# A change to a kernel

A Trainium2 kernel in raw Bass. Each change is traced through the code before it is run; then its result is given, and at the end why.

## The inputs

From the reference program:

~~~python
D_MODEL = 1024
BATCH = 1
SEQ = 256
DEPTH = 2
CTX_LEN = 256
GRID_W = 64
EPS = 1e-6
FOURIER_GROUPS = 4
FOURIER_GD = 64
FOURIER_W = FOURIER_GROUPS * FOURIER_GD
ATT_HEADS = 8
ATT_KV_HEADS = 2
ATT_GROUP = ATT_HEADS // ATT_KV_HEADS
HEAD_DIM = 64
ATT_W = ATT_HEADS * HEAD_DIM
ATT_KV_W = ATT_KV_HEADS * HEAD_DIM
HG_HEADS = 4
HG_DK = 64
HG_DV = 64
HG_W = HG_HEADS * HG_DK
MIX_W = FOURIER_W + ATT_W + HG_W
OFF_FOURIER = 0
OFF_Q = OFF_FOURIER + FOURIER_W
OFF_K = OFF_Q + ATT_W
OFF_V = OFF_K + ATT_KV_W
OFF_FF = OFF_V + ATT_KV_W
OFF_FB = OFF_FF + HG_W
OFF_I = OFF_FB + HG_W
OFF_HQ = OFF_I + HG_W
OFF_G = OFF_HQ + HG_W
PROJ_W = OFF_G + HG_W
D_FF = -(-8 * D_MODEL // (3 * 256)) * 256
ROPE_THETA = 10000.0
Q_BLOCK = 128
HG_CHUNK = 64
N_MIXERS = 2
A_Q_HEADS = 16
A_KV_HEADS = 4
A_HALF_WINDOW = 128
B_GROUPS = ((128, 1), (512, 4), (2048, 16))
B_Q_HEADS = 8
B_KV_HEADS = 2
D_FF_2 = -(-8 * D_MODEL // (3 * 256)) * 256
A_OUT = A_Q_HEADS * HEAD_DIM
RMS_EPS = 1e-6
def setup_inputs(seed=0):
    out = dict(first_inputs(seed))
    for name, value in second_inputs(seed + 1).items():
        if name != "x":
            out[name + "_2"] = value
    return out
def setup_inputs(seed=0):
    import zlib
    import numpy as np
    out = dict(_drawn_inputs(seed))
    spreads = {}
    factors = {'q_norm': 8.0,
     'k_norm': 8.0,
     'hg_norm': 7.557,
     'final_norm': 2.717,
     'norm_mix_2': 4.686,
     'a_sink_2': 64.0,
     'norm_ffn_2': 3.371}
    for name, (base, spread) in spreads.items():
        noise = np.random.default_rng([zlib.crc32(name.encode()), seed]).standard_normal(out[name].shape)
        drawn = base * np.exp(spread * noise) if base else spread * noise
        out[name] = jnp.asarray(drawn.astype(out[name].dtype))
    for name, factor in factors.items():
        out[name] = (out[name] * factor).astype(out[name].dtype)
    return out
~~~

## The kernel

This version passes the check below. Parts that the changes do not touch are left out, as marked.

~~~python
from contextlib import ExitStack
import numpy as np
import concourse.bass as bass
from concourse import mybir
P = 128
F32 = mybir.dt.float32
F32R = mybir.dt.float32r
U8 = mybir.dt.uint8
ALU = mybir.AluOpType
ACT = mybir.ActivationFunctionType
AX = mybir.AxisListType
D = 1024
KD = D // P
N = 256
DH = 64
FF = 2816
NF = FF // P
# ... lines 18 to 21 left out
RAW = 4
HIGH = 3
# ... lines 24 to 26 left out
ADA = 24
# ... lines 28 to 41 left out
    masks.insert(0, np.eye(P, dtype=np.float32))
# ... lines 43 to 54 left out
def fourier_tables():
    t = 2 * np.pi * (np.outer(np.arange(N), np.arange(N)) % N) / N
    cs = np.concatenate([np.cos(t), np.sin(t)], 1).astype(np.float32).reshape(2, P, 2 * N).transpose(1, 0, 2)
    t = 2 * np.pi * (np.outer(np.arange(DH), np.arange(DH)) % DH) / DH
    cols = [np.kron(np.eye(2), f / 128.0).astype(np.float32) for f in (np.cos(t), -np.sin(t))]
    return np.ascontiguousarray(cs), np.ascontiguousarray(np.stack(cols, 1))
# ... lines 61 to 68 left out
def tables():
    sums, tails, masks = level_matrices()
    cos, sin = rope_tables()
    cs, cols = fourier_tables()
    return {"t_sums": sums, "t_tails": tails, "t_masks": masks, "t_cos": cos, "t_sin": sin, "t_cs": cs,
            "t_cols": cols, "t_dist": distance_tables(), "t_ident": np.eye(P, dtype=np.float32)}
def tiles_of(layer, stage):
    if stage == "mix":
        return (0, 1, 2, 3) if layer < 2 else (0, 1)
    return (0, 1, 2, 3) if layer == 0 else (0, 1)
def conds_of(layer, chunk=0):
    if layer >= 2:
        return (2,)
    return (0, 1) if layer == 0 or chunk < 8 else (0,)
# ... lines 83 to 90 left out
def proj_jobs(layer):
    return [(j, t) for j, (a, b) in enumerate(col_groups(layer)) for t in tiles_of(layer, "mix") if cols_of(layer, t, a, b)]
# ... lines 93 to 100 left out
def out_loads(l):
    return [(8, 256)] * 4 if l < 3 else [(4, 512)] * 2
def load_plan():
    out = []
    for l in range(4):
        out += [("win", l, j) for j in range(len(col_groups(l)))]
        out += [("wo", l, j) for j in range(len(out_loads(l)))]
        for half in range(halves(l)):
            out += [("gu", l, f) for f in hidden_tiles(l, half)]
            out += [("dn", l, half, h, c) for h in range(2) for c in range(len(down_chunks(l, half)))]
    return out
def ada_plan():
    out = {}
# ... lines 114 to 125 stand in the diff
        for t in tiles_of(l, "ffn"):
            s = (0, 1, 2, 3) if t < 2 else (2, 3)
            for h in range(8):
                kv = h // 4
                out.append(dict(t=t, h=h, og=(t, 0), oc=h, keys=[(h // 2, kv, s[0] * P, len(s) * P, 0)], half=h % 2,
                                vals=[(i, OFF_V + DH * kv) for i in s], bias=None, size=len(s) * P))
    elif l == 2:
        for t in X_TILES:
            for h in range(16):
                out.append(dict(t=t, h=h, og=(t, h // 8), oc=h % 8, keys=[(h // 2, h // 4, 0, N, 0)], half=h % 2,
                                vals=[(i, 1280 + DH * (h // 4)) for i in X_TILES], bias=[(0, slopes(16)[h])], size=N))
    else:
        for t in X_TILES:
            for h in range(8):
                kv = h // 4
                out.append(dict(t=t, h=h, og=(t, 0), oc=h, half=h % 2, size=3 * N,
                                keys=[((8 * g + h) // 2, 2 * g + kv, 0, N, g * N) for g in range(3)],
# ... lines 143 to 163 left out
def half_buffer_last(l, s, p, q):
    steps = [s2 for s2, _, _, out in scan_steps(l) if out]
    n = 4 * steps.index(s) + 2 * p + q - 3
    return None if n < 0 else (steps[n // 4], (n % 4) // 2, n % 2)
class Counts:
    def __init__(self, nc, ctx, first=None):
        self.nc, self.ctx, self.first = nc, ctx, first
        self.sems, self.count, self.at = {}, {}, {}
        self.banks, self.tenants = {}, []
    def sem(self, name):
        if name not in self.sems:
            self.sems[name] = self.ctx.enter_context(self.nc.semaphore(name))
        return self.sems[name]
    def made(self, name, *key, by=1):
        self.count[name] = self.count.get(name, 0) + by
        self.at[(name, *key)] = self.count[name]
        return self.sem(name), by
    def upto(self, name, *key):
        return self.sem(name), self.first.at[(name, *key)] if self.first else 1
    def drained(self, *key):
        if not self.first:
            return self.sem("drained_act"), 1
# ... lines 186 to 189 left out
def block_kernel(nc, io, first=None):
    ctx = ExitStack()
    with ctx:
        count = Counts(nc, ctx, first)
        made, upto, drained = count.made, count.upto, count.drained
        base = [-(-nc.sbuf_base // 32) * 32]
        def place(name, offset, shape, dt=F32):
            return nc.alloc_sbuf_tensor_at(name, shape, dt, offset=offset)
        def sb(name, shape, dt=F32):
            offset = base[0]
            n = int(np.prod(shape[1:])) * (1 if dt == U8 else 4)
            base[0] += -(-n // 32) * 32
            return place(name, offset, shape, dt)
        X = sb("X", [P, 4, D])
        HTH = sb("HTH", [P, KD, 512], F32R)
        a1 = base[0]
        A1 = sb("A1", [P, NF * 512])
        a2 = base[0]
        A2 = sb("A2", [P, 11264])
# ... lines 209 to 216 left out
        raw_at = base[0]
        raw = sb("raw", [P, RAW, SLOT])
        wlow = place("wlow", raw_at, [P, RAW, SLOT], F32R)
        whigh = sb("whigh", [P, HIGH, SLOT], F32R)
        dist_at = base[0]
        SUMS = sb("SUMS", [P, 2, 8 * P], F32R)
        DIST = place("DIST", dist_at, [P, 4, 2, N])
        TAILS = sb("TAILS", [P, 2, P], F32R)
        tb_masks = sb("tb_masks", [P, 2, 8, P], U8)
        tb_cols = sb("tb_cols", [P, 2, P])
        tb_cos = sb("tb_cos", [P, 2, DH])
        tb_sin = sb("tb_sin", [P, 2, DH])
        ident = sb("ident", [P, P])
        ones = sb("ones", [P, P])
        lb = sb("lb", [P, 2, 256])
        grow = sb("grow", [P, 2, D])
        cond = sb("cond", [P, 3, 8])
        condt = sb("condt", [P, 2, 24])
        modc = sb("modc", [P, 2, 48, 2])
        scl = sb("scl", [P, 2, 8])
        gcol = sb("gcol", [P, 4, 8])
        ms = sb("ms", [P, 16])
        lnm = sb("lnm", [P, 16])
        rs = sb("rs", [P, 16])
        nw = sb("nw", [P, 16])
        nmax = sb("nmax", [P, 2, 16])
        lsum = sb("lsum", [P, 2, 16])
# ... lines 244 to 250 stand in the diff
        G10 = A1[:, 9728:10368].rearrange("p (h c) -> p h c", h=10)
        GROW3 = A1[:, 10368:10560].rearrange("p (h c) -> p h c", h=3)
# ... lines 253 to 263 stand in the diff
        KT = [cut(3072, 1536).rearrange("p (k c) -> p k c", c=512 if l < 2 else 256) for l in range(4)]
        SB = cut(4608, 1536).rearrange("p (b c) -> p b c", b=2)
        PB = cut(6144, 1536).rearrange("p (b c) -> p b c", b=2)
        PT = cut(7680, 1536).rearrange("p (b c) -> p b c", b=2)
        KDUP = cut(9216, 768)
        QN, QM = cut(9984, 640), cut(10624, 640)
        QR = cut(4608, 640)
        HW = cut(0, 2304).rearrange("p (b j c) -> p b j c", b=2, j=9)
        QW = cut(2304, 3072).rearrange("p (b j h c) -> p b j h c", b=3, j=4, h=2)
        KW = cut(5376, 2048).rearrange("p (b j c) -> p b j c", b=2, j=8)
        AS = cut(7424, 1024).rearrange("p (d h c) -> p d h c", d=2, h=4)
        QP = cut(8448, 256).rearrange("p (b c) -> p b c", b=2)
        KT2 = cut(8704, 256).rearrange("p (k c) -> p k c", k=2)
        LF, HE, HS, SF = cut(8960, 256), cut(9216, 256), cut(9472, 256), cut(9728, 256)
        ST = cut(9984, 512).rearrange("p (d k c) -> p d k c", d=2, k=2)
        KS, HK = cut(10496, 256), cut(10752, 256)
# ... lines 280 to 283 left out
        bank = [ctx.enter_context(nc.psum_tensor(f"bank{b}", [P, 512], F32)) for b in range(NBANKS + 2)]
# ... lines 285 to 287 left out
        loads = load_plan()
        index = {key: n for n, key in enumerate(loads)}
        ada_by = ada_plan()
        def load_size(key):
            kind, l = key[:2]
            if kind == "dn":
                return 512 * len(down_chunks(l, key[2])[key[4]])
            return SLOT
        def raw_slot(key):
            return raw[:, index[key] % RAW, 0:load_size(key)]
        def parts(key):
            n = index[key]
            return whigh[:, n % HIGH, 0:load_size(key)], wlow[:, n % RAW, 0:load_size(key)]
        def last_use(key):
            kind, l = key[:2]
            if kind == "win":
                t = [t for j, t in proj_jobs(l) if j == key[2]][-1]
                return upto("product", "u", l, key[2], t)
            if kind == "wo":
                return upto("product", "x1", l, key[2], tiles_of(l, "ffn")[-1])
            if kind == "gu":
                return upto("product", "up", l, key[2])
            if key[4] < len(down_chunks(l, key[2])) - 1:
                return upto("down_part", *key[1:])
            return upto("product", "x2", l, key[2], key[3], tiles_of(l, "ffn")[-1])
        def stage_done(l, st):
            if st == "mix":
# ... lines 315 to 320 stand in the diff
            return w, b
        block = ctx.enter_context(nc.Block())
        @block.sync
        def _(sp):
            for name, dst, src in (
                ("cond_in", cond[:, 0, :], io["c"][0].rearrange("(p k) -> p k", k=8)),
# ... lines 327 to 348 stand in the diff
                    w = (io["w_in"][l] if l < 2 else io["a_w_in_2"][0] if l == 2 else io["b_w_in_2"][0])
                    a, b = col_groups(l)[key[2]]
                    sp.dma_start(to.rearrange("p (k c) -> p k c", k=KD), rows(w, 0, KD)[:, :, a:b]) \
                        .then_inc(*made(sem, key, by=16))
                elif kind == "wo":
                    w = (io["w_out"][l] if l < 2 else io["a_w_out_2"][0] if l == 2 else io["b_w_out_2"][0])
                    k, c = out_loads(l)[key[2]]
                    sp.dma_start(to.rearrange("p (k c) -> p k c", k=k), rows(w, 0, k)[:, :, c * key[2]:c * key[2] + c]) \
                        .then_inc(*made(sem, key, by=16))
                elif kind == "gu":
                    dst = to.rearrange("p (g k c) -> p g k c", g=2, k=KD)
                    if l < 2:
                        g, u = io["w_gate"][l], io["w_up"][l]
                    else:
                        g, u = io["ffn_w_in_2"][l - 2][:, 0:FF], io["ffn_w_in_2"][l - 2][:, FF:2 * FF]
                    for i, w in enumerate((g, u)):
                        sp.dma_start(dst[:, i], rows(w, 0, KD)[:, :, P * key[2]:P * key[2] + P]) \
                            .then_inc(*made(sem, key, by=16))
                else:
                    w = io["w_down"][l] if l < 2 else io["ffn_w_out_2"][l - 2]
                    f = down_chunks(l, key[2])[key[4]]
                    h = key[3]
                    sp.dma_start(to.rearrange("p (k c) -> p k c", k=len(f)),
                                 rows(w, f[0], len(f))[:, :, 512 * h:512 * h + 512]).then_inc(*made(sem, key, by=16))
            sp.wait_ge(*upto("final", 3))
            sp.dma_start(io["out"][0].rearrange("(t p) d -> p t d", p=P), X[:, 0:2, :]).then_inc(*made("out_written", by=16))
            sp.wait_ge(*upto("out_written"))
        @block.gpsimd
        def _(pool):
            nc.gpsimd.memset(ones[:, :], 1.0).then_inc(*made("ones_set"))
            with nc.allow_non_contiguous_dma(reason="eight gains to a partition"):
                for i in range(2):
# ... lines 381 to 399 stand in the diff
                    pool.wait_ge(*upto("norm_low", l, "mix", tiles_of(l, "mix")[-1], 1))
                    pool.dma_start(TCS, io["t_cs"]).then_inc(*made("gains_in", l, by=16))
                    pool.dma_start(W4, io["w_four"][l].rearrange("(k p) c -> p k c", p=P)).then_inc(*made("gains_in", l, by=16))
                    for i, g in enumerate((io["q_norm"][l], io["k_norm"][l], io["hg_norm"][l])):
                        pool.dma_start(GROW3[:, i, :], g.partition_broadcast(P)).then_inc(*made("gains_in", l, by=16))
                    if l == 1:
                        for d in range(2):
                            pool.dma_start(LOGIT[:, d], io["hg_lb_logits"][d].partition_broadcast(P)) \
                                .then_inc(*made("logits_in", by=16))
                if l == 1:
# ... lines 410 to 419 stand in the diff
                    pool.dma_start(grow[:, 0, :], g.partition_broadcast(P)).then_inc(*made("final_gain_in", l, by=16))
        @block.tensor
        def _(pe):
            tenants = []
            def open_bank(*key):
                b = len(tenants) % NBANKS
# ... lines 426 to 430 left out
            def mm(out, lhsT, rhs, start, stop):
                return nc.tensor.matmul(out, lhsT, rhs, start=start, stop=stop, skip_group_check=True)
            def mm3(out, left, right, first, last):
                (lh, ll), (rh, rl) = left, right
                mm(out, lh, rh, first, False)
                mm(out, lh, rl, False, False)
                return mm(out, ll, rh, False, last)
            def need_parts(key):
                pe.wait_ge(*upto("split_low", key))
            def turn(out, in_):
                k = in_.shape[0]
# ... lines 442 to 457 stand in the diff
                    pe.wait_ge(*upto("normed", l, st, t))
                    for b in range(2):
                        ps = open_bank("h", l, st, t, b)
                        for i in range(4):
                            last = turn(ps[:, P * i:P * i + P], XN[:, t % 2, P * (4 * b + i):P * (4 * b + i) + P])
                        last.then_inc(*made("product", "h", l, st, t, b))
            def h_ready(l, st):
                for t in tiles_of(l, st):
# ... lines 466 to 468 left out
            def beside(key):
                for c in waiting:
                    modulation(*c)
                waiting[:] = ada_by.get(key, [])
            def project(l):
                h_ready(l, "mix")
                for j, (a, b) in enumerate(col_groups(l)):
# ... lines 476 to 478 left out
                    for t in [t for j2, t in proj_jobs(l) if j2 == j]:
                        ps = open_bank("u", l, j, t)
                        r = slice(P * t, P * t + P)
# ... lines 482 to 490 left out
            def fourier(l, g):
# ... lines 492 to 494 left out
                if g == 0:
                    pe.wait_ge(*upto("tables_in"))
                    pe.wait_ge(*upto("gains_in", l))
                for d in range(2):
                    ps = open_bank("fa", l, g, d)
                    for k in range(2):
                        last = mm(ps[:, :], U[:, tt[k], P * d:P * d + P], TCS[:, k, :], k == 0, k == 1)
                    last.then_inc(*made("product", "fa", l, g, d))
                ps = open_bank("fy", l, g)
                for d in range(2):
                    pe.wait_ge(*drained("fa", l, g, d))
                    for k in range(2):
                        last = mm(ps[:, N * d:N * d + N], tb_cols[:, k, :], FA[:, d, N * k:N * k + N], k == 0, k == 1)
                last.then_inc(*made("product", "fy", l, g))
            def fourier_out(l, g):
                pe.wait_ge(*drained("fy", l, g))
                ps = open_bank("ff", l, g)
                for c in range(2):
                    for k in range(2):
                        last = mm(ps[:, N * c:N * c + N], W4[:, k, P * c:P * c + P], U[:, 2 * g + k, 0:256], k == 0, k == 1)
                last.then_inc(*made("product", "ff", l, g))
            def head_turns(l):
                for t in tiles_of(l, "mix"):
# ... lines 518 to 521 left out
                    src = QN_of(l, t)
# ... lines 523 to 534 left out
                for t in tiles_of(l, "mix"):
# ... lines 536 to 659 left out
            def gate_rows(l, st):
                for i in range(2 if l == 0 else 1):
                    for h in range(2):
                        pe.wait_ge(*upto("diagonal", l, st, i, h))
                        ps = open_bank("g", l, st, i, h)
                        mm(ps[:, :], ones[:, :], DIAG, True, True).then_inc(*made("product", "g", l, st, i, h))
# ... lines 666 to 750 left out
        def _(act):
# ... lines 752 to 756 left out
            def inverse_root(*key, n):
# ... lines 758 to 760 left out
                nc.scalar.activation(rs[:, 0:n], lnm[:, 0:n], ACT.Exp, scale=-0.5).then_inc(*made("root_guess", *key))
            def made_now(name):
                return count.sem(name), count.count[name]
            def split(n):
                if n < len(loads):
                    act.wait_ge(*upto(f"weights{n % RAW}", loads[n]))
                    if n >= HIGH:
                        act.wait_ge(*last_use(loads[n - HIGH]))
                    nc.scalar.activation(parts(loads[n])[0], raw_slot(loads[n]), ACT.Copy).then_inc(*made("split_high", loads[n]))
            waiting = []
            def beside(key):
                for c in waiting:
                    modulation(*c)
                waiting[:] = ada_by.get(key, [])
            def modulation(l, j):
                ps = take("mod", l, j)
                nc_ = len(conds_of(l, j))
                nc.scalar.activation(modc[:, l % 2, 2 * j:2 * j + 2, 0:nc_],
                                     ps[:, 0:4].rearrange("p (c i) -> p c i", i=2)[:, :, 0:nc_], ACT.Copy) \
                    .then_inc(*made("drained_act", "mod", l, j))
            def squares(l, st, tiles):
                for n, t in enumerate(tiles):
                    if st == "mix" and l == 0:
                        act.wait_ge(*upto("x_in"))
                    elif st == "mix" and l == 2:
                        act.wait_ge(*upto("final", 1))
                    elif st == "ffn":
                        act.wait_ge(*drained(*stage_done(l, "mix")))
                    else:
                        m = l if st == "final" else l - 1
                        act.wait_ge(*drained(*stage_done(m, "ffn")))
                    if n >= 2:
                        act.wait_ge(*upto("squared", l, st, tiles[n - 2]))
                    nc.scalar.activation(XN[:, t % 2, :], X[:, t, :], ACT.Square, accum_out=lsum[:, 0, t:t + 1]) \
                        .then_inc(*made("squared", l, st, t))
                inverse_root(l, st, n=len(tiles))
            def norm_take(l, st):
                act.wait_ge(*upto("scales", l, st))
                base = 0 if st == "mix" else 24
                for t in tiles_of(l, st):
# ... lines 801 to 804 left out
                    for k in range(4):
                        last = nc.scalar.activation(G[:, 0, P * k:P * k + P], ps[:, P * k:P * k + P], ACT.Identity,
                                                    scale=scl[:, i, k:k + 1], bias=modc[:, l % 2, base + k, i:i + 1])
# ... lines 808 to 833 left out
                for t in tiles_of(l, "mix"):
# ... lines 835 to 848 left out
            def attention(l):
                units = attention_units(l)
                groups = out_groups(l)
                def probs(n):
# ... lines 853 to 858 left out
                    src = SB[:, n % 2, 0:u["size"]] if u["bias"] else psum("sc", l, n, 0)[:, 0:u["size"]]
# ... lines 860 to 884 left out
            def recurrence(l):
                steps = scan_steps(l)
                def gates(n):
                    s, t, d, has_out = steps[n]
                    act.wait_ge(*upto("gate_in", l, s))
                    nc.scalar.activation(HE, HS, ACT.Exp, scale=-1.0).then_inc(*made("gate_exp", l, s))
# ... lines 891 to 898 left out
                for n, (s, t, d, has_out) in enumerate(steps):
                    if has_out:
# ... lines 901 to 907 left out
                        for p in range(2):
                            for b in range(2):
                                ps = take("e", l, s, p, b)
                                nc.scalar.activation(HW[:, p, 1 + 4 * b:5 + 4 * b, :],
                                                     ps[:, :].rearrange("p (j c) -> p j c", j=4), ACT.Exp) \
                                    .then_inc(*made("drained_act", "e", l, s, p, b))
                    if s < 6:
                        ps = take("sf", l, s)
                        nc.scalar.activation(SF, ps[:, 0:256], ACT.Exp)
                        nc.scalar.activation(TOT[:, s % 2, :], ps[:, 256:258], ACT.Exp).then_inc(*made("drained_act", "sf", l, s))
                    if n + 1 < len(steps):
                        gates(n + 1)
                for t in tiles_of(l, "ffn"):
# ... lines 921 to 923 left out
                    nc.scalar.activation(HE, U[:, t, OFF_G:OFF_G + 256], ACT.Exp, scale=-1.0).then_inc(*made("silu_exp", l, t))
            def mixed_turns(l):
                for t in tiles_of(l, "ffn"):
# ... lines 927 to 932 left out
            def gate_rows(l, st):
                for i in range(2 if l == 0 else 1):
                    for h in range(2):
                        ps = take("g", l, st, i, h)
                        if st == "ffn":
                            act.wait_ge(*drained(*stage_done(l, "mix")))
                        nc.scalar.activation(grow[:, i, 512 * h:512 * h + 512], ps[:, :], ACT.Copy) \
                            .then_inc(*made("drained_act", "g", l, st, i, h))
            def project_out(l):
                for j in range(len(out_loads(l))):
                    split(index[("wo", l, j)] + HIGH)
            def feed_forward(l):
                n = P * len(tiles_of(l, "ffn"))
                ath, atl = hidden[halves(l)]
                for half in range(halves(l)):
                    fs = hidden_tiles(l, half)
                    def high(f):
                        act.wait_ge(*drained("up", l, f))
                        if f == fs[0] and half:
                            act.wait_ge(*last_use(("dn", l, 0, 1, len(down_chunks(l, 0)) - 1)))
                        nc.scalar.activation(ath[:, f - fs[0], 0:n], G[:, f % 2, 0:n], ACT.Copy).then_inc(*made("hidden_high", l, f))
                    for f in fs:
# ... lines 955 to 960 left out
                        split(index[("gu", l, f)] + HIGH)
                        beside(("gu", l, f))
                    high(fs[-1])
                    for h in range(2):
                        for c in range(len(down_chunks(l, half))):
                            key = ("dn", l, half, h, c)
# ... lines 967 to 986 stand in the diff
                    if l == 1:
                        act.wait_ge(*upto("logits_less"))
                        nc.scalar.activation(LOGIT, LOGIT, ACT.Exp).then_inc(*made("logits_exp"))
                    for g in range(2 if l == 0 else 1):
                        fourier(l, g)
                head_turns(l)
# ... lines 993 to 998 left out
                gate_rows(l, "mix")
                project_out(l)
                gate_rows(l, "ffn")
                squares(l, "ffn", tiles_of(l, "ffn"))
                norm_take(l, "ffn")
                feed_forward(l)
                if l in (1, 3):
                    squares(l, "final", X_TILES)
        @block.vector
        def _(dve):
            V = nc.vector
            def link(ins):
                ins.then_inc(*made("dve_link"))
                dve.wait_ge(count.sem("dve_link"), count.count["dve_link"])
            def take(*key):
                dve.wait_ge(*upto("product", *key))
                return psum(*key)
            def as_float(ap):
                return ap.bitcast(F32)
            def split(n):
                if n < len(loads):
                    dve.wait_ge(*upto("split_high", loads[n]))
# ... lines 1021 to 1031 stand in the diff
                    if i < len(cs) - 1:
                        continue
                link(last)
                for k in range(1, 8):
                    for i in range(len(cs)):
                        a = ACC[:, n % 2, i, :]
                        last = V.scalar_tensor_tensor(out=a, in0=w[:, k, :], scalar=cond[:, cs[i], k:k + 1], in1=a,
                                                      op0=ALU.mult, op1=ALU.add)
                    if k < 7:
                        link(last)
                last.then_inc(*made("ada_sum", l, j))
# ... lines 1043 to 1055 left out
            def scales(l, st):
                base = 8 if st == "mix" else 32
                n = len(conds_of(l, 0 if st == "mix" else 16))
                for j in range(8) if st == "mix" else range(8, ADA):
                    dve.wait_ge(*drained("mod", l, j))
                src = modc[:, l % 2, base:base + 8, 0:n].rearrange("p k i -> p i k")
                if l < 2:
                    V.tensor_scalar(scl[:, 0:n, :], src, 1.0, None, ALU.add).then_inc(*made("scales", l, st))
                else:
                    dve.wait_ge(*upto("gains2_in"))
                    link(V.tensor_scalar(scl[:, 0:n, :], src, 1.0, None, ALU.add))
                    V.tensor_tensor(scl[:, 0, :], scl[:, 0, :], gcol[:, 2 * (l - 2) + (st == "ffn"), :], ALU.mult) \
                        .then_inc(*made("scales", l, st))
            last_norm = [None]
            def norm(l, st):
                tiles = tiles_of(l, st)
                if st == "ffn":
# ... lines 1073 to 1085 stand in the diff
            def norm_take(l, st, t):
                base = 0 if st == "mix" else 24
                i = cond_of_tile(t) if l < 2 else 0
                ps = take("h", l, st, t, 1)
                if last_norm[0]:
                    dve.wait_ge(*upto("norm_low", *last_norm[0], 1))
                last_norm[0] = (l, st, t)
                for k in range(4):
                    last = V.tensor_scalar(G[:, 1, P * k:P * k + P], ps[:, P * k:P * k + P], scl[:, i, 4 + k:5 + k],
                                           modc[:, l % 2, base + 4 + k, i:i + 1], ALU.mult, ALU.add)
                last.then_inc(*made("drained_dve", "h", l, st, t, 1))
                for b in range(2):
                    dve.wait_ge(*upto("norm_high", l, st, t, b))
                    r = slice(P * t, P * t + P)
                    V.tensor_tensor(HTL[:, 4 * b:4 * b + 4, r], G[:, b, :].rearrange("p (k c) -> p k c", k=4),
                                    as_float(HTH[:, 4 * b:4 * b + 4, r]), ALU.subtract).then_inc(*made("norm_low", l, st, t, b))
            def project(l):
                for j in range(len(col_groups(l))):
                    split(index[("win", l, j)] + HIGH)
                    for c in ada_by.get(("win", l, j), []):
                        ada_sum(*c)
            def project_out(l):
                for j, (_, n) in enumerate(out_loads(l)):
                    for t in tiles_of(l, "ffn"):
                        i = cond_of_tile(t) if l < 2 else 0
                        dve.wait_ge(*drained("g", l, "mix", i, n * j // 512))
                        ps = take("x1", l, j, t)
                        link(V.tensor_tensor(ps[:, 0:n], ps[:, 0:n], grow[:, i, n * j:n * j + n], ALU.mult))
                        x = X[:, t, n * j:n * j + n]
                        V.tensor_tensor(x, ps[:, 0:n], x, ALU.add).then_inc(*made("drained_dve", "x1", l, j, t))
                    split(index[("wo", l, j)] + HIGH)
# ... lines 1117 to 1128 left out
            def mixed_turns(l):
                for t in tiles_of(l, "ffn"):
                    for b, (k0, cols) in enumerate(mix_banks(l)):
                        n = len(cols)
                        dve.wait_ge(*upto("mixed_high", "m", l, t, b))
                        r = slice(P * t, P * t + P)
                        V.tensor_tensor(HTL[:, k0:k0 + n, r], psum("m", l, t, b)[:, 0:P * n].rearrange("p (k c) -> p k c", k=n),
                                        as_float(HTH[:, k0:k0 + n, r]), ALU.subtract).then_inc(*made("drained_dve", "m", l, t, b))
            def gains(l):
# ... lines 1138 to 1140 left out
                if l == 0:
                    dve.wait_ge(*upto("tables_in"))
# ... lines 1143 to 1152 left out
                tiles = tiles_of(l, "mix")
# ... lines 1154 to 1158 left out
                            dve.wait_ge(*upto("product", "kT", l, tiles[n - 1], 4 * ((nk - 1) // 4)))
# ... lines 1160 to 1168 left out
                        dve.wait_ge(*upto("product", "kT", l, tiles[n - 1], 0))
# ... lines 1170 to 1255 left out
            def recurrence(l):
# ... lines 1257 to 1287 left out
                for n, (s, t, d, has_out) in enumerate(steps):
# ... lines 1289 to 1343 left out
                    if s < 6:
                        ps = take("su", l, s)
                        for p in range(2):
                            for hh in range(2):
                                r = slice(DH * hh, DH * hh + DH)
# ... lines 1349 to 1354 left out
                for t in tiles_of(l, "ffn"):
# ... lines 1356 to 1361 left out
                    link(V.tensor_reduce(nw[:, 0:4], hs4, AX.X, ALU.add))
# ... lines 1363 to 1377 left out
            def gate_rows(l, st):
                base = 16 if st == "mix" else 40
                for i in range(2 if l == 0 else 1):
                    for h in range(2):
                        if h or i:
                            dve.wait_ge(*upto("product", "g", l, st, i if h else i - 1, 1 - h))
                        elif st == "ffn":
                            dve.wait_ge(*upto("product", "g", l, "mix", 1 if l == 0 else 0, 1))
                        for c in range(4):
                            k = base + 4 * h + c
                            last = V.tensor_scalar(DIAG[:, c, :], ident[:, :], modc[:, l % 2, k, i:i + 1], None, ALU.mult)
                        last.then_inc(*made("diagonal", l, st, i, h))
            def feed_forward(l):
                n = P * len(tiles_of(l, "ffn"))
                ath, atl = hidden[halves(l)]
                for half in range(halves(l)):
# ... lines 1394 to 1396 left out
                        V.tensor_tensor(atl[:, f - fs[0], 0:n], G[:, f % 2, 0:n], as_float(ath[:, f - fs[0], 0:n]), ALU.subtract) \
                            .then_inc(*made("hidden", l, f))
                    for f in fs:
                        ps = take("up", l, f)
                        dve.wait_ge(*drained("gate", l, f))
                        V.tensor_tensor(G[:, f % 2, 0:n], ps[:, 0:n], G[:, f % 2, 0:n], ALU.mult) \
# ... lines 1403 to 1418 stand in the diff
                            ps = take("x2", l, half, h, t)
                            link(V.tensor_tensor(ps[:, :], ps[:, :], grow[:, i, 512 * h:512 * h + 512], ALU.mult))
                            x = X[:, t, 512 * h:512 * h + 512]
                            V.tensor_tensor(x, ps[:, :], x, ALU.add).then_inc(*made("drained_dve", "x2", l, half, h, t))
            dve.wait_ge(*upto("ident_in"))
            dve.wait_ge(*upto("cond_exp"))
# ... lines 1425 to 1435 stand in the diff
                if l < 2:
                    gains(l)
                    for g in range(2 if l == 0 else 1):
                        fourier(l, g)
                heads(l)
                attention(l)
# ... lines 1442 to 1446 left out
                gate_rows(l, "mix")
# ... lines 1448 to 1451 left out
                if l in (1, 3):
                    row_norms(l, "final", X_TILES)
                    dve.wait_ge(*upto("final_gain_in", l))
                    for t in X_TILES:
                        last = V.scalar_tensor_tensor(out=X[:, t, :], in0=X[:, t, :], scalar=rs[:, t:t + 1],
# ... lines 1457 to 1459 left out
_INS = ["x", "c", "ctx", "c_ctx", "w_ada", "b_ada", "w_in", "w_four", "q_norm", "k_norm", "hg_lb_logits", "hg_norm",
        "w_out", "w_gate", "w_up", "w_down", "final_norm", "c_2", "ada_w_2", "ada_b_2", "norm_mix_2", "norm_ffn_2",
        "ffn_w_in_2", "ffn_w_out_2", "a_w_in_2", "a_w_out_2", "a_sink_2", "b_w_in_2", "b_w_out_2", "final_norm_2"]
def kernel(**inputs):
# ... lines 1464 to 1467 left out
    arrays.update({f"in_{n}": a for n, a in consts.items()})
    counts = None
    for _ in range(2):
        nc = bacc.Bacc("TRN2", target_bir_lowering=False, num_devices=1)
        io = {n[3:]: nc.dram_tensor(n, a.shape, mybir.dt.from_np(a.dtype), kind="ExternalInput").ap()
              for n, a in arrays.items()}
        io["out"] = nc.dram_tensor("out_0", (1, N, D), F32, kind="ExternalOutput").ap()
        counts = block_kernel(nc, io, counts)
    r = run(nc, [arrays], core_ids=[0])
    return r.results[0]["out_0"]
~~~

## The check

Each version is built for the chip and then run in the instruction-level simulator with its race detector on. The run must end, and the outputs must be finite and agree with the reference within bounds. A version can fail by a data race, a semaphore race, a deadlock, NaN or inf, wrong values, a read of memory that it has not written, or a refusal by the build. The simulator fills memory that was never written with NaN and refuses most reads of bytes that still belong to an earlier tile. The race detector takes semaphore waits and drains, with what follows from them, as order. Queue order serves between TensorE's matmuls and transposes, except in the row-tile case below; on another engine it does not order a compute instruction's write after an earlier compute instruction's read, whatever the distance. It also counts as data races, when nothing orders them, two engines on one PSUM bank and 32-partition quadrant, reads included; two matmuls from different row tiles of one tiling mode into one bank and quadrant; and two Pool instructions in which different Q7 cores both read or both write the same 16 partitions, the cores being counted from each operand's start partition. A wait on an engine's compute instruction covers its earlier compute instructions. Most reads of SBUF or PSUM bytes last written under another tensor's name are refused, padding included.

## Change 1, to the kernel above

~~~diff
--- before.py
+++ after.py
@@ -114,12 +114,12 @@
     for j in range(8):
         out[("win", 0, j)] = [(0, 8 + 2 * j), (0, 9 + 2 * j)]
     for l in range(3):
-        todo = [(l + 1, j) for j in range(ADA)]
-        for key in load_plan():
-            if key[1] == l and (key[0] == "dn" or (key[0] == "gu" and (key[2] % 2 == 1 or key[2] == 0))) and todo:
-                out[key] = [todo.pop(0)]
-        assert not todo
+        keys = [key for key in load_plan() if key[1] == l and key[0] in ("gu", "dn")][1:-1]
+        for j in range(ADA):
+            out[keys[j * len(keys) // ADA]] = [(l + 1, j)]
     return out
+def on_tensor_engine(l, j):
+    return l == 0 and (j < 8 or j % 2 == 1)
 def attention_units(l):
     out = []
     if l < 2:
@@ -244,7 +244,10 @@
         sinkn = sb("sinkn", [P, 16])
         sinke = sb("sinke", [P, 2, 16])
         rinv = sb("rinv", [P, 8])
+        ACC = sb("ACC", [P, 2, 2, 256])
+        BIAS = sb("BIAS", [P, 256])
         TOT = sb("TOT", [P, 2, 2])
+        assert base[0] <= 229344
         U = A1[:, 0:9216].rearrange("p (t c) -> p t c", t=4)
         XN = A1[:, 9216:11264].rearrange("p (b c) -> p b c", b=2)
         W4 = A1[:, 9216:9728].rearrange("p (k c) -> p k c", k=2)
@@ -253,11 +256,10 @@
         DIAG = A1[:, 10560:11072].rearrange("p (h c) -> p h c", h=4)
         def cut(start, n):
             return A2[:, start:start + n]
-        STAGE = cut(0, 4352)
+        STAGE = A1[:, 0:4352]
         G = cut(4096, 1024).rearrange("p (b c) -> p b c", b=2)
-        AW = [cut(5632 + 2304 * b, 2304) for b in range(2)]
-        ACC = cut(10240, 1024).rearrange("p (b i c) -> p b i c", b=2, i=2)
-        TCS = cut(4608, 1024).rearrange("p (k c) -> p k c", k=2)
+        AW = [cut(5120 + 2048 * b, 2048).rearrange("p (k c) -> p k c", k=8) for b in range(3)]
+        TCS = cut(4096, 1024).rearrange("p (k c) -> p k c", k=2)
         FA = cut(6656, 1024).rearrange("p (d c) -> p d c", d=2)
         LOGIT = cut(8192, 1024).rearrange("p (d l c) -> p d l c", d=2, l=2)
         QT = [cut(0, 3072).rearrange("p (k c) -> p k c", c=512 if l < 2 else 256) for l in range(4)]
@@ -315,6 +317,9 @@
                 return ("x1", l, len(out_loads(l)) - 1, tiles_of(l, "ffn")[-1])
             return ("x2", l, halves(l) - 1, 1, tiles_of(l, "ffn")[-1])
         ada_chunks = [(l, j) for l in range(4) for j in range(ADA)]
+        beside_load = {ada_chunks.index(c): index[key] for key, cs in ada_by.items() for c in cs}
+        def ada_key(l, j):
+            return ("mod", l, j) if on_tensor_engine(l, j) else (l, j)
         def ada_w(l):
             w = io["w_ada"][l] if l < 2 else io["ada_w_2"][l - 2]
             b = io["b_ada"][l] if l < 2 else io["ada_b_2"][l - 2]
@@ -327,22 +332,51 @@
                 ("cond_in", cond[:, 1, :], io["c_ctx"].rearrange("(p k) -> p k", k=8)),
                 ("cond_in", cond[:, 2, :], io["c_2"][0].rearrange("(p k) -> p k", k=8)),
                 ("ident_in", ident[:, :], io["t_ident"]),
-                ("x_in", X[:, 0:2, :], io["x"][0].rearrange("(t p) d -> p t d", p=P)),
-                ("x_in", X[:, 2:4, :], io["ctx"][0].rearrange("(t p) d -> p t d", p=P)),
-                ("stage_in", STAGE[:, 0:2048], io["t_sums"].rearrange("p d c -> p (d c)")),
-                ("stage_in", STAGE[:, 2048:2304], io["t_tails"].rearrange("p d c -> p (d c)")),
-                ("stage_in", STAGE[:, 2304:4352], io["t_masks"].rearrange("p d c -> p (d c)")),
-                ("tables_in", tb_cols[:, :, :], io["t_cols"]),
-                ("tables_in", tb_cos[:, :, :], io["t_cos"]),
-                ("tables_in", tb_sin[:, :, :], io["t_sin"]),
             ):
                 sp.dma_start(dst, src).then_inc(*made(name, by=16))
+            def ada_load(l, j):
+                n = ada_chunks.index((l, j))
+                if n >= 3:
+                    sp.wait_ge(*upto("product" if on_tensor_engine(*ada_chunks[n - 3]) else "ada_sum", *ada_key(*ada_chunks[n - 3])))
+                w, b = ada_w(l)
+                if j == 0:
+                    if l:
+                        sp.wait_ge(*upto("product", "mod", l - 1, ADA - 1))
+                    sp.dma_start(BIAS[0:ADA, :], b.rearrange("(j c) -> j c", c=256)).then_inc(*made("bias_in", l, by=16))
+                sp.dma_start(AW[n % 3], w.rearrange("(p k) c -> p k c", k=8)[:, :, 256 * j:256 * j + 256]) \
+                    .then_inc(*made(f"ada_weights{n % 3}", l, j, by=16))
+            for j in range(8):
+                ada_load(0, j)
+                if j == 2:
+                    for t, name in ((0, "x"), (2, "ctx")):
+                        sp.dma_start(X[:, t:t + 2, :], io[name][0].rearrange("(t p) d -> p t d", p=P)) \
+                            .then_inc(*made("x_in", by=16))
             def rows(w, a, n):
                 return w[a * P:(a + n) * P, :].rearrange("(k p) c -> p k c", p=P)
+            def load_tables():
+                for name, dst, src in (
+                    ("stage_in", STAGE[:, 0:2048], io["t_sums"].rearrange("p d c -> p (d c)")),
+                    ("stage_in", STAGE[:, 2048:2304], io["t_tails"].rearrange("p d c -> p (d c)")),
+                    ("stage_in", STAGE[:, 2304:4352], io["t_masks"].rearrange("p d c -> p (d c)")),
+                    ("tables_in", tb_cols[:, :, :], io["t_cols"]),
+                    ("tables_in", tb_cos[:, :, :], io["t_cos"]),
+                    ("tables_in", tb_sin[:, :, :], io["t_sin"]),
+                ):
+                    sp.dma_start(dst, src).then_inc(*made(name, by=16))
+            next_chunk, open_layer = 8, 0
             for n, key in enumerate(loads):
                 kind, l = key[:2]
+                if n == RAW - 1:
+                    load_tables()
                 if n >= RAW:
-                    sp.wait_ge(*last_use(loads[n - RAW]))
+                    used = n - RAW
+                    sp.wait_ge(*last_use(loads[used]))
+                    if loads[used] == ("wo", loads[used][1], len(out_loads(loads[used][1])) - 1):
+                        open_layer = loads[used][1] + 1
+                    while next_chunk < len(ada_chunks) and ada_chunks[next_chunk][0] <= open_layer \
+                            and (next_chunk < 11 or beside_load[next_chunk - 3] <= used):
+                        ada_load(*ada_chunks[next_chunk])
+                        next_chunk += 1
                 to = raw_slot(key)
                 sem = f"weights{n % RAW}"
                 if kind == "win":
@@ -381,19 +415,6 @@
                     for k, g in enumerate(("norm_mix_2", "norm_ffn_2")):
                         pool.dma_start(gcol[:, 2 * i + k, :], io[g][i].rearrange("(k p) -> p k", p=P)) \
                             .then_inc(*made("gains2_in", by=16))
-            def ada_load(l, j):
-                n = ada_chunks.index((l, j))
-                if n >= 2:
-                    pool.wait_ge(*upto("product", "mod", *ada_chunks[n - 2]))
-                w, b = ada_w(l)
-                dst = AW[n % 2]
-                pool.dma_start(dst[:, 0:2048].rearrange("p (k c) -> p k c", k=8),
-                               w.rearrange("(p k) c -> p k c", k=8)[:, :, 256 * j:256 * j + 256]) \
-                    .then_inc(*made(f"ada_weights{n % 2}", l, j, by=16))
-                pool.dma_start(dst[0:1, 2048:2304], b[256 * j:256 * j + 256].rearrange("(a c) -> a c", a=1)) \
-                    .then_inc(*made(f"ada_weights{n % 2}", l, j, by=16))
-            for j in range(ADA):
-                ada_load(0, j)
             for l in range(4):
                 pool.wait_ge(*upto("product", "h", l, "mix", tiles_of(l, "mix")[-1], 1))
                 if l < 2:
@@ -410,10 +431,6 @@
                     pool.wait_ge(*upto("product", "m", 1, 1, 0))
                     pool.dma_start(DIST[:, :, :, :], io["t_dist"]).then_inc(*made("dist_in", by=16))
                     pool.dma_start(sinkn[:, :], io["a_sink_2"][0].partition_broadcast(P)).then_inc(*made("dist_in", by=16))
-                pool.wait_ge(*upto("product", *stage_done(l, "mix")))
-                if l < 3:
-                    for j in range(ADA):
-                        ada_load(l + 1, j)
                 if l in (1, 3):
                     pool.wait_ge(*drained(*stage_done(l, "ffn")))
                     g = io["final_norm"] if l == 1 else io["final_norm_2"]
@@ -442,16 +459,27 @@
                 return nc.tensor.transpose(out, in_, ident[0:k, 0:k])
             def modulation(l, j):
                 n = ada_chunks.index((l, j))
-                pe.wait_ge(*upto(f"ada_weights{n % 2}", l, j))
-                pe.wait_ge(*upto("ada_sum", l, j))
+                if j == 0:
+                    pe.wait_ge(*upto("bias_in", l))
                 if n == 0:
                     pe.wait_ge(*upto("ones_set"))
+                    pe.wait_ge(*upto("cond_ready"))
+                if on_tensor_engine(l, j):
+                    pe.wait_ge(*upto(f"ada_weights{n % 3}", l, j))
+                else:
+                    pe.wait_ge(*upto("ada_sum", l, j))
                 ps = open_bank("mod", l, j)
-                for i in range(len(conds_of(l, j))):
-                    for c in range(2):
+                nc_ = len(conds_of(l, j))
+                for c in range(2):
+                    r = slice(P * c, P * c + P)
+                    if on_tensor_engine(l, j):
+                        for k in range(8):
+                            mm(ps[:, 2 * c:2 * c + nc_], AW[n % 3][:, k, r], cond[:, 0:nc_, k], k == 0, False)
+                    for i in range(nc_):
                         o = ps[:, 2 * c + i:2 * c + i + 1]
-                        mm(o, ACC[:, n % 2, i, P * c:P * c + P], ones[:, 0:1], True, False)
-                        last = mm(o, AW[n % 2][0:1, 2048 + P * c:2048 + P * c + P], ones[0:1, 0:1], False, True)
+                        if not on_tensor_engine(l, j):
+                            mm(o, ACC[:, n % 2, i, r], ones[:, 0:1], True, False)
+                        last = mm(o, BIAS[0:ADA, r], ident[0:ADA, j:j + 1], False, True)
                 last.then_inc(*made("product", "mod", l, j))
             def norm_turn(l, st):
                 for t in tiles_of(l, st):
@@ -967,20 +995,22 @@
                             split(index[key] + HIGH)
                             beside(key)
                 beside(None)
+            act.wait_ge(*upto("cond_in"))
+            nc.scalar.activation(condt[:, 0, :], cond[:, :, :].rearrange("p i k -> p (i k)"), ACT.Exp, scale=-1.0) \
+                .then_inc(*made("cond_exp"))
+            squares(0, "mix", tiles_of(0, "mix"))
+            for n in range(HIGH):
+                split(n)
+            for j in range(8):
+                modulation(0, j)
             act.wait_ge(*upto("stage_in"))
             nc.scalar.activation(SUMS[:, :, :].rearrange("p d c -> p (d c)"), STAGE[:, 0:2048], ACT.Copy)
             nc.scalar.activation(tb_masks[:, :, :, :].rearrange("p d j c -> p (d j c)"), STAGE[:, 2304:4352], ACT.Copy)
             nc.scalar.activation(TAILS[:, :, :].rearrange("p d c -> p (d c)"), STAGE[:, 2048:2304], ACT.Copy) \
                 .then_inc(*made("sums_set"))
-            act.wait_ge(*upto("cond_in"))
-            nc.scalar.activation(condt[:, 0, :], cond[:, :, :].rearrange("p i k -> p (i k)"), ACT.Exp, scale=-1.0) \
-                .then_inc(*made("cond_exp"))
-            for n in range(HIGH):
-                split(n)
-            for j in range(8):
-                modulation(0, j)
             for l in range(4):
-                squares(l, "mix", tiles_of(l, "mix"))
+                if l:
+                    squares(l, "mix", tiles_of(l, "mix"))
                 norm_take(l, "mix")
                 project(l)
                 if l < 2:
@@ -1021,11 +1051,13 @@
                     high, low = parts(loads[n])
                     V.tensor_tensor(low, raw_slot(loads[n]), as_float(high), ALU.subtract).then_inc(*made("split_low", loads[n]))
             def ada_sum(l, j):
+                if on_tensor_engine(l, j):
+                    return
                 n = ada_chunks.index((l, j))
-                dve.wait_ge(*upto(f"ada_weights{n % 2}", l, j))
+                dve.wait_ge(*upto(f"ada_weights{n % 3}", l, j))
                 if n >= 2:
                     dve.wait_ge(*upto("product", "mod", *ada_chunks[n - 2]))
-                w = AW[n % 2][:, 0:2048].rearrange("p (k c) -> p k c", k=8)
+                w = AW[n % 3]
                 cs = conds_of(l, j)
                 for i in range(len(cs)):
                     last = V.tensor_scalar(ACC[:, n % 2, i, :], w[:, 0, :], cond[:, cs[i], 0:1], None, ALU.mult)
@@ -1073,13 +1105,17 @@
                     dve.wait_ge(*drained("h", l, "mix", tiles_of(l, "mix")[-1], 1))
                 elif l:
                     dve.wait_ge(*drained("h", l - 1, "ffn", tiles_of(l - 1, "ffn")[-1], 1))
-                scales(l, st)
                 row_norms(l, st, tiles)
+                if (l, st) == (0, "mix"):
+                    for j in range(HIGH):
+                        split(j)
                 for n, t in enumerate(tiles):
                     if n >= 2:
                         dve.wait_ge(*upto("product", "h", l, st, tiles[n - 2], 1))
                     V.tensor_scalar(XN[:, t % 2, :], X[:, t, :], rs[:, t:t + 1], None, ALU.mult) \
                         .then_inc(*made("normed", l, st, t))
+                    if n == 1:
+                        scales(l, st)
                     if n:
                         norm_take(l, st, tiles[n - 1])
                 norm_take(l, st, tiles[-1])
@@ -1403,16 +1439,16 @@
                             .then_inc(*made("drained_dve", "up", l, f))
                         if f > fs[0]:
                             low(f - 1)
-                        split(index[("gu", l, f)] + HIGH)
                         for c in ada_by.get(("gu", l, f), []):
                             ada_sum(*c)
+                        split(index[("gu", l, f)] + HIGH)
                     low(fs[-1])
                     for h in range(2):
                         for c in range(len(down_chunks(l, half))):
                             key = ("dn", l, half, h, c)
-                            split(index[key] + HIGH)
                             for a in ada_by.get(key, []):
                                 ada_sum(*a)
+                            split(index[key] + HIGH)
                         for t in tiles_of(l, "ffn"):
                             i = cond_of_tile(t) if l < 2 else 0
                             dve.wait_ge(*drained("g", l, "ffn", i, h))
@@ -1425,11 +1461,8 @@
             flat = cond[:, :, :].rearrange("p i k -> p (i k)")
             link(V.tensor_scalar(condt[:, 0, :], condt[:, 0, :], 1.0, None, ALU.add))
             link(V.reciprocal(condt[:, 1, :], condt[:, 0, :]))
-            link(V.tensor_tensor(flat, flat, condt[:, 1, :], ALU.mult))
-            for j in range(8):
-                ada_sum(0, j)
-                if j < HIGH:
-                    split(j)
+            V.tensor_tensor(flat, flat, condt[:, 1, :], ALU.mult).then_inc(*made("cond_ready"))
+            dve.wait_ge(*upto("cond_ready"))
             for l in range(4):
                 norm(l, "mix")
                 project(l)
~~~

### Trace

1. The hunks, in order.
- `ada_plan`: chunks of layer l+1 are spread over `keys[j*len(keys)//24]`; new `on_tensor_engine`.
- `ACC` (4096 B) and `BIAS` (1024 B) become own tensors; new assert.
- `STAGE` moves to `A1[:, 0:4352]`; three `AW` at A2 5120, 7168, 9216; `TCS` moves to 4096..5120.
- `beside_load`, `ada_key`.
- SP takes `ada_load` (`ada_weights0..2`, `bias_in`); `x_in` after chunk 2; tables at load 3.
- Pool loses `ada_load` with its `product mod` waits, and the wait on `stage_done(l,"mix")`.
- PE `modulation` reads `AW`, `cond`, `BIAS`, `ident`.
- ACT start reordered; `STAGE` copies after `modulation(0,7)`.
- DVE `ada_sum` skips TensorE chunks.
- DVE `norm`: `scales` moves to `n == 1`; `split(0..2)` moves in.
- DVE `ada_sum` before `split`.
- New `cond_ready`.

2. Space. With `SLOT` = 8×256 = 2048: X and HTH 32768, A1 and A2 90112, raw and whigh 57344, SUMS to grow 24576, small tensors 2016, ACC and BIAS 5120; total 211936. The Trainium skill, "SBUF — State Buffer", gives a 16 KiB descriptor scratch; with that as base the end is 228320, 1024 under 229344. Lines 209 to 216 and `sbuf_base` are not printed, so the sum covers printed tensors only.

3. PE `modulation`, TensorE path, chunk (0,0). c=0: eight matmuls into columns 0:2, `start` at k=0, then bias matmuls add into columns 0 and 1. c=1: `start` clears the bank's bits only after columns 0:2 are complete. The DVE path finishes each column before the next `True`. `AW[p,k,r]` is row 8p+k, matching `cond[p,i,k]`; `BIAS[0:24, r]` against `ident[0:24, j]` selects row j, both starting at partition 0. All 24 rows are written by the DMA behind `bias_in`. Does PE know `ident` has landed? DVE waits `ident_in` before it makes `cond_ready`, and PE waits `cond_ready` at n=0.

4. Start-up waits. `ada_load(0,3)` waits `product mod 0,0`, and `ada_load(0,7)` waits `mod 0,4`. ACT drains mod banks only after `split(0..2)`, whose loads follow `ada_load(0,7)` on SP. Five banks must therefore open without a drain. `NBANKS` is not printed; `NBANKS + 2` banks out of 8 allow up to 6, which suffices. `x_in` is issued before the first SP wait, so `squares(0,"mix")` and `row_norms` proceed; `stage_in` is issued at n=3 with no wait ahead of it after chunk 7.

5. The SP `while`. n=4, used=0: chunks 8, 9, 10 wait `mod 5, 6, 7`. Chunk 11 waits `ada_sum 0,8`, which DVE runs after `split(3)`; load 3 is already issued. Chunk 12 waits `product mod 0,9`, done at `beside(win 1)`, needing only loads ≤ 1. Chunk 13 has `beside_load[10]` = 1 and is held to n=5. In the FFN the distinctness of keys needs `len(keys)` ≥ 24; `down_chunks` is not printed, but 22 gu loads plus at least four dn loads less 2 give 24. Chunk m is issued once the load beside chunk m−3 is used and `open_layer` has reached its layer, before DVE needs it. The largest lookup is `beside_load[92]`, which exists. No cycle shows.

6. `AW` and `BIAS` reuse. Slot n%3 is reloaded after its reader of n−3 (`product mod` or `ada_sum`), one DMA per semaphore at a time. `BIAS` is reloaded after `product mod l-1, 23`. The removed Pool wait on the last `x1` product returns as `last_use` of the last `wo` load, which sets `open_layer`. `FA` (6656..7680) overlaps AW0 and AW1; its writer follows a `fa` product, later on PE than `mod 0,23`, and PE waited `ada_sum 0,22`. `ACC[:, n % 2]` keeps its wait on `product mod` n−2.

7. `TCS` now lies exactly on `G`. Its DMA follows `norm_low l mix last 1`, the final read of `G`, which covers DVE's earlier ones and, through `norm_high`, ACT's. `KT` for l<2 uses kv 0 and 1, 3072..4096, just below it.

8. `STAGE` overlaps `U` tiles 0 and 1. ACT reads `STAGE`, then runs `norm_take`; DVE waits `norm_high` and makes `norm_low`. The waits in `h_ready` and the writer of `U` are left out, so the last link of this chain is not printed.

9. The moved `scales`. For (0,"mix"), tiles (0,1,2,3), trip n=1 on DVE:
- `normed` t=1 is written.
- `scales`: waits `drained mod 0..7`, then `V.tensor_scalar(scl[:, 0:n, :], src, 1.0, None, ALU.add).then_inc(*made("scales", l, st))`, without `link`.
- `norm_take(0,"mix",0)`: `take("h",0,"mix",0,1)` waits a PE product; `last_norm[0]` is None; the next instruction reads `scl[:, i, 4 + k:5 + k]` as a pointer scalar.

Does the wait on `product h 0 mix 0 1` follow from the `scl` write? `norm_turn` waits `normed` t=0, made before `scales`. Its banks are tenants 8 and 9, whose earlier tenants are mod chunks drained by ACT before ACT waits on `scales`. The only printed wait on `scales` is ACT's. DVE's `norm_take` and this part of `norm` are printed in full and hold no such wait. In later stages the extra wait is on the previous stage's `norm_low`, also older than the write.

Before the change `row_norms` and the round trip through `normed` and PE stood between: `normed` was made after `scales`, so the `h` product covered the write. Now `normed` t=0 precedes it and no DVE instruction lies between write and read. The Trainium skill, "VectorE: DVE Perf Modes", warns that the pipeline flush does not make a same-engine read after write safe, and that a per-partition scalar written by the instruction just before is read stale without a semaphore. The write and read of `scl` are unordered on every schedule.

10. Remaining places. The `scl` write against ACT's earlier reads is covered by the previous stage's `norm_high` waits. `cond` is read by DVE after `dve.wait_ge(*upto("cond_ready"))`. `XN` is written after `row_norms`, whose waits on `squared` are left out. Swapping `ada_sum` and `split` changes no operand.

11. Weighing. The build should fit by about 1 KiB on the printed tensors, and the start-up cycle depends on an unprinted `NBANKS` below 5, which is only possible. The `scl` read after write in step 9 is certain and is met in the first norm of layer 0, before the `U` and `FA` reuses. The forecast is a data race on `scl` between `scales` and DVE's `norm_take`.

Verdict before the run: it fails with a data race (chance of passing: 14 in 100).

### Result

The version failed with a data race.

~~~text
RaceCondition: Single-core race (core 0)
READ(scl_77) without proper synchronization with prior op WRITE(scl_77) which is DVE instruction #14, but this READ is only synchronized with DVE instructions through #12.
Prior Instruction I-16329 : DVE TensorScalarPtr wait:S[drained_act]>=8 out=[dt.float32@scl_77_set:[[16, 128], [1, 16]]] in=[dt.float32@modc_76_set+16:[[192, 128], [1, 2], [2, 8]], 1] op0=AluOpType.add reverse0=False op1=AluOpType.bypass reverse1=False apply_transpose=False is_tensor_scalar_addr=False is_scalar_tensor_tensor=False is_tensor_tensor_scan=False negate_second_output=False  update:S[scales]++1
Current Instruction I-16331 : DVE TensorScalarPtr wait:S[product]>=10 out=[dt.float32@A2_52_set+4608:[[11264, 128], [1, 128]]] in=[dt.float32@bank3_set:[[512, 128], [1, 128]], dt.float32@scl_77_set+4:[[16, 128], [1, 1]], dt.float32@modc_76_set+8:[[192, 128], [1, 1]]] op0=AluOpType.mult reverse0=False op1=AluOpType.add reverse1=False apply_transpose=False is_tensor_scalar_addr=False is_scalar_tensor_tensor=False is_tensor_tensor_scan=False negate_second_output=False 
~~~

## Trying a fix

Step 9 found this fault: #14 is the `scl` write of `scales`, behind `drained_act` >= 8; the read is the first in `norm_take`. Its `product` >= 10 reaches back only to #12, `normed` of tile 0. The repair must make DVE wait on `scales` before `norm_take`.

~~~diff
--- before.py
+++ after.py
@@ -1117,4 +1117,5 @@
                     if n == 1:
                         scales(l, st)
+                        dve.wait_ge(*upto("scales", l, st))
                     if n:
                         norm_take(l, st, tiles[n - 1])
~~~

The wait follows the increment it counts on the same engine and holds for every layer and both stages, so each `norm_take` on DVE is ordered after the last `scl` write. It adds no tile and no count, and it cannot close a cycle, since `scales` has already been issued. The remaining risk is a second fault hidden behind the first: the reuse of `STAGE`, `AW` or `FA`, or an `ada_load` wait later in the schedule. The printed waits cover these, so a pass is likely. Chance of passing: 82 in 100.

The patched version passed the check.

The run confirms that a wait on `scales` closes the race; the patched version was not run on a chip. The patch cures the fault and keeps the move, giving up only the overlap of the `scl` write with the read behind it. "must make DVE wait" is too strong: `scales` before `normed` also served. "The printed waits cover these" is false for `STAGE` and `FA`: step 8 leaves its last link unprinted, and the code that writes `FA` is left out too.

## Why change 1 failed

The deciding rule is that a DVE read needs a wait or a drain that orders it after the write, also when the writer is DVE itself; the message reports that this read has none. In the original kernel `scales` stood before `row_norms` and `normed`, so the wait on the `h` product covered the write.

A chip would likely be harmed. The Trainium skill, "VectorE: DVE Perf Modes", gives a per-partition scalar from `tensor_reduce` read stale by the next DVE instruction without a semaphore. Here the PE product can be finished before the write, so nothing need delay the read.

The trace in hindsight. Step 9 decided it and named both instructions and the lost protection.

Step 5 has one false phrase: `product mod 0,9` "needing only loads ≤ 1". It follows `mod 0,8` on PE, which waits `ada_sum 0,8`, run after `split(3)`, so it needs load 3. That load is already issued, so no cycle arises.

`bank3` for tenant 9 gives `NBANKS` = 6, which closes the doubt of steps 4 and 11. The patched version differs by one wait and passes, so the assert of step 2 holds and the `STAGE`, `FA` and `TCS` reuses pass the checker. No second fault showed.

Steps 2, 4, 5, 6, 8 and 10 rested partly on left-out lines.

To carry over. When a DVE instruction that writes a tensor is moved later in its queue, check each DVE reader for a wait or a drain that orders it after the write in its new place. A wait on another engine's product covers the write only if that product depends on an increment made at or after the write.
